# Reordering of the split-precision matmuls in the transposed GEMM helper and the first feed-forward slabs, with removal of an unused pad tile and an unused mode

A Trainium2 kernel in Tile, reviewed for correctness before it was run.

## The reference

~~~python
import math
import jax, jax.numpy as jnp
from jax import lax
import numpy as np
D_MODEL = 2048
BATCH = 1
SEQ = 256
DEPTH = 1
N_HEADS = 16
HEAD_DIM = 128
N_KV_HEADS = 4
KV_REP = N_HEADS // N_KV_HEADS
D_ATTN = N_HEADS * HEAD_DIM
D_KV = N_KV_HEADS * HEAD_DIM
IDX_HEADS = 8
IDX_DIM = 64
TOPK_MAX = 256
Q_BLOCK = 128
SGU_CHUNK = 128
SGU_GROUPS = 16
D_SGU = D_MODEL
SGU_GROUP_DIM = D_SGU // SGU_GROUPS
D_FF = 4 * D_MODEL
REL_BUCKETS = 32
REL_MAX_DIST = 128
EPS = 1e-6
N_BRANCHES = 2
COL_SIZES = (D_ATTN, D_KV, D_KV, IDX_HEADS * IDX_DIM, IDX_DIM, IDX_HEADS,
             D_SGU, D_SGU, D_MODEL, D_MODEL)
D_IN = 2 * D_ATTN // 2 + 2 * D_KV + IDX_HEADS * IDX_DIM + IDX_DIM + IDX_HEADS + 2 * D_SGU + N_BRANCHES * D_MODEL
kernel_name = "hybrid_dsa_sgu_gated_block"
def rms_norm(x, g):
    xf = x.astype(jnp.float32)
    y = xf * lax.rsqrt(jnp.mean(xf * xf, axis=-1, keepdims=True) + EPS)
    return (y * g.astype(jnp.float32)).astype(x.dtype)
def layer_norm(x, g, b):
    xf = x.astype(jnp.float32)
    mu = jnp.mean(xf, axis=-1, keepdims=True)
    var = jnp.mean(jnp.square(xf - mu), axis=-1, keepdims=True)
    y = (xf - mu) * lax.rsqrt(var + EPS)
    return (y * g.astype(jnp.float32) + b.astype(jnp.float32)).astype(x.dtype)
def rel_bucket(dist):
    n = jnp.maximum(dist, 0)
    max_exact = REL_BUCKETS // 2
    nf = jnp.maximum(n, 1).astype(jnp.float32)
    large = max_exact + (jnp.log(nf / max_exact) / math.log(REL_MAX_DIST / max_exact)
                         * (REL_BUCKETS - max_exact)).astype(jnp.int32)
    large = jnp.minimum(large, REL_BUCKETS - 1)
    return jnp.where(n < max_exact, n, large)
def sparse_attention(q, k, v, qi, ki, wi, rel_bias):
    B, T = q.shape[0], q.shape[1]
    L = k.shape[1]
    top_k = min(TOPK_MAX, L // 4)
    nb = T // Q_BLOCK
    def to_blocks(a):
        return a.reshape((B, nb, Q_BLOCK) + a.shape[2:]).swapaxes(0, 1)
    starts = jnp.arange(nb, dtype=jnp.int32) * Q_BLOCK
    key_pos = jnp.arange(L, dtype=jnp.int32)
    ki32 = ki.astype(jnp.float32)
    idx_scale = (IDX_HEADS ** -0.5) * (IDX_DIM ** -0.5)
    def block(args):
        qb, qib, wib, start = args
        q_pos = start + jnp.arange(Q_BLOCK, dtype=jnp.int32)
        s = jnp.einsum('bqhd,bsd->bqhs', qib.astype(jnp.float32), ki32)
        score = jnp.einsum('bqh,bqhs->bqs', wib.astype(jnp.float32) * idx_scale, jax.nn.relu(s))
        causal = key_pos[None, :] <= q_pos[:, None]
        score = jnp.where(causal[None], score, -jnp.inf)
        _, idx = lax.top_k(score, top_k)
        valid = idx <= q_pos[None, :, None]
        k_sel = jax.vmap(lambda kb, ib: kb[ib])(k, idx)
        v_sel = jax.vmap(lambda vb, ib: vb[ib])(v, idx)
        qg = qb.reshape(B, Q_BLOCK, N_KV_HEADS, KV_REP, HEAD_DIM)
        logits = jnp.einsum('bqgrd,bqngd->bqgrn', qg, k_sel).astype(jnp.float32) * (HEAD_DIM ** -0.5)
        bucket = rel_bucket(q_pos[None, :, None] - idx)
        bias = rel_bias[bucket].astype(jnp.float32)
        bias = bias.reshape(B, Q_BLOCK, top_k, N_KV_HEADS, KV_REP).transpose(0, 1, 3, 4, 2)
        logits = jnp.where(valid[:, :, None, None, :], logits + bias, -1e30)
        p = jax.nn.softmax(logits, axis=-1).astype(v.dtype)
        o = jnp.einsum('bqgrn,bqngd->bqgrd', p, v_sel)
        return o.reshape(B, Q_BLOCK, D_ATTN)
    out = lax.map(block, (to_blocks(q), to_blocks(qi), to_blocks(wi), starts))
    return out.swapaxes(0, 1).reshape(B, T, D_ATTN)
def spatial_gating(u, v, ln_g, ln_b, w_s, b_s):
    B, T = v.shape[0], v.shape[1]
    nc = T // SGU_CHUNK
    vn = layer_norm(v, ln_g, ln_b)
    vc = vn.reshape(B, nc, SGU_CHUNK, SGU_GROUPS, SGU_GROUP_DIM)
    mask = jnp.tril(jnp.ones((SGU_CHUNK, SGU_CHUNK), dtype=bool))
    ws = jnp.where(mask[None], w_s, jnp.zeros_like(w_s))
    mixed = jnp.einsum('gts,bcsgd->bctgd', ws, vc) + b_s.T[None, None, :, :, None]
    return u * mixed.reshape(B, T, D_SGU)
def setup_inputs(seed: int = 0) -> dict:
    key = jax.random.key(seed)
    ks = jax.random.split(key, 16)
    f32 = jnp.float32
    d_in = sum(COL_SIZES)
    x = jax.random.normal(ks[0], (BATCH, SEQ, D_MODEL), f32)
    rel_bias = 0.5 * jax.random.normal(ks[1], (REL_BUCKETS, N_HEADS), f32)
    norm1_g = 1.0 + 0.01 * jax.random.normal(ks[2], (DEPTH, D_MODEL), f32)
    w_in = jax.random.normal(ks[3], (DEPTH, D_MODEL, d_in), f32) * D_MODEL ** -0.5
    sgu_ln_g = 1.0 + 0.01 * jax.random.normal(ks[4], (DEPTH, D_SGU), f32)
    sgu_ln_b = 0.01 * jax.random.normal(ks[5], (DEPTH, D_SGU), f32)
    sgu_w = jax.random.normal(ks[6], (DEPTH, SGU_GROUPS, SGU_CHUNK, SGU_CHUNK), f32) * SGU_CHUNK ** -0.5
    sgu_b = 1.0 + 0.01 * jax.random.normal(ks[7], (DEPTH, SGU_GROUPS, SGU_CHUNK), f32)
    w_out = jax.random.normal(ks[8], (DEPTH, D_MODEL, D_MODEL), f32) * D_MODEL ** -0.5
    norm2_g = 1.0 + 0.01 * jax.random.normal(ks[9], (DEPTH, D_MODEL), f32)
    w_ff1 = jax.random.normal(ks[10], (DEPTH, D_MODEL, D_FF), f32) * D_MODEL ** -0.5
    w_ff2 = jax.random.normal(ks[11], (DEPTH, D_FF, D_MODEL), f32) * D_FF ** -0.5
    final_g = 1.0 + 0.01 * jax.random.normal(ks[12], (D_MODEL,), f32)
    return {"x": x, "rel_bias": rel_bias, "norm1_g": norm1_g, "w_in": w_in,
            "sgu_ln_g": sgu_ln_g, "sgu_ln_b": sgu_ln_b, "sgu_w": sgu_w, "sgu_b": sgu_b,
            "w_out": w_out, "norm2_g": norm2_g, "w_ff1": w_ff1, "w_ff2": w_ff2,
            "final_g": final_g}
def reference(x, rel_bias, norm1_g, w_in, sgu_ln_g, sgu_ln_b, sgu_w, sgu_b,
              w_out, norm2_g, w_ff1, w_ff2, final_g):
    B, T, _ = x.shape
    split_pts = [int(p) for p in np.cumsum(COL_SIZES)[:-1]]
    for l in range(DEPTH):
        h = rms_norm(x, norm1_g[l])
        proj = jnp.einsum('btd,dc->btc', h, w_in[l])
        q, k, v, qi, ki, wi, u_s, v_s, ga, gb = jnp.split(proj, split_pts, axis=-1)
        q = q.reshape(B, T, N_HEADS, HEAD_DIM)
        k = k.reshape(B, T, N_KV_HEADS, HEAD_DIM)
        v = v.reshape(B, T, N_KV_HEADS, HEAD_DIM)
        qi = qi.reshape(B, T, IDX_HEADS, IDX_DIM)
        attn = sparse_attention(q, k, v, qi, ki, wi, rel_bias)
        sgu = spatial_gating(jax.nn.gelu(u_s), jax.nn.gelu(v_s),
                             sgu_ln_g[l], sgu_ln_b[l], sgu_w[l], sgu_b[l])
        merged = jax.nn.sigmoid(ga) * attn + jax.nn.sigmoid(gb) * sgu
        x = x + jnp.einsum('btc,cd->btd', merged, w_out[l])
        h2 = rms_norm(x, norm2_g[l])
        ff = jnp.square(jax.nn.relu(jnp.einsum('btd,df->btf', h2, w_ff1[l])))
        x = x + jnp.einsum('btf,fd->btd', ff, w_ff2[l])
    return rms_norm(x, final_g)
_first_inputs = setup_inputs
def setup_inputs(seed=0):
    import zlib
    import numpy as np
    out = dict(_first_inputs(seed))
    spreads = {}
    factors = {}
    for name, (base, spread) in spreads.items():
        noise = np.random.default_rng([zlib.crc32(name.encode()), seed]).standard_normal(out[name].shape)
        drawn = base * np.exp(spread * noise) if base else spread * noise
        out[name] = __import__('jax').numpy.asarray(drawn.astype(out[name].dtype))
    for name, factor in factors.items():
        out[name] = (out[name] * factor).astype(out[name].dtype)
    return out
_narrow_inputs = setup_inputs
def setup_inputs(seed=0):
    out = dict(_narrow_inputs(seed))
    wider = {'norm1_g': 5.01,
     'sgu_ln_g': 12.0,
     'sgu_ln_b': 12.0,
     'sgu_b': 12.0,
     'norm2_g': 7.29,
     'final_g': 6.55}
    for name, times in wider.items():
        mean = out[name].mean()
        out[name] = (mean + times * (out[name] - mean)).astype(out[name].dtype)
    return out
_drawn_inputs = setup_inputs
def setup_inputs(seed=0):
    import zlib
    import numpy as np
    out = dict(_drawn_inputs(seed))
    spreads = {}
    factors = {}
    for name, (base, spread) in spreads.items():
        noise = np.random.default_rng([zlib.crc32(name.encode()), seed]).standard_normal(out[name].shape)
        drawn = base * np.exp(spread * noise) if base else spread * noise
        out[name] = __import__('jax').numpy.asarray(drawn.astype(out[name].dtype))
    for name, factor in factors.items():
        out[name] = (out[name] * factor).astype(out[name].dtype)
    return out
~~~

## The kernel before

This version passed the check below.

~~~python
from collections import deque
from contextlib import ExitStack
import numpy as np
import concourse.bass as bass
import concourse.tile as tile
from concourse import mybir
from concourse.masks import make_identity
from concourse._compat import with_exitstack
F32 = mybir.dt.float32
F32R = mybir.dt.float32r
AF = mybir.ActivationFunctionType
ALU = mybir.AluOpType
AX = mybir.AxisListType
P = 128
T = 256
NB = T // P
D = 2048
KT = D // P
H = 16
DH = 128
G = 4
REP = H // G
NI = 8
DI = 64
DFF = 8192
NH = 2
FH = DFF // P // NH
TOPK = 64
EPS = 1e-6
CW = 512
NC = D // CW
KH = KT // 2
NEG = -1e30
FILL = -1e38
TAKEN = -3e38
ATT_SCALE = DH ** -0.5
IDX_SCALE = (NI ** -0.5) * (DI ** -0.5)
TW = 384
@with_exitstack
def hybrid_block(ctx: ExitStack, tc: tile.TileContext, xT, x_nat, w_qk, w_ki, w_k, w_v, w_q, w_vs, w_u, w_g, w_o, w_1, w_2,
                 sgu_wT, sgu_b, g1T, g2T, gf, ln_g, ln_b, rel, onehot, out):
    nc = tc.nc
    const = ctx.enter_context(tc.tile_pool(name="const", bufs=1))
    wts = ctx.enter_context(tc.tile_pool(name="wts", bufs=3))
    big = ctx.enter_context(tc.tile_pool(name="big", bufs=7))
    sm = ctx.enter_context(tc.tile_pool(name="sm", bufs=2))
    pad = ctx.enter_context(tc.tile_pool(name="pad", bufs=1))
    padt = pad.tile([P, 256], F32, name="padt")
    nc.vector.memset(padt, 0.0)
    dram = ctx.enter_context(tc.tile_pool(name="dram", bufs=1, space=bass.MemoryType.DRAM))
    acc = ctx.enter_context(tc.tile_pool(name="acc", bufs=4, space=bass.MemoryType.PSUM))
    aux = ctx.enter_context(tc.tile_pool(name="aux", bufs=4, space=bass.MemoryType.PSUM))
    def bigtile(name, dtype=F32):
        return big.tile([P, 4096], dtype, tag="big", name=name)
    def pairtile(name):
        return bigtile(name, F32R).rearrange("p (k t) -> p k t", k=KH)
    def auxtile(name):
        return aux.tile([P, 512], F32, tag="aux", name=name)
    def worktile(name, dtype=F32):
        return sm.tile([P, 512], dtype, tag="work", name=name, bufs=9)
    def foldtile(name):
        return sm.tile([P, T], F32, tag="fold", name=name, bufs=4)
    todo = deque()
    def idle():
        pass
    def background(n=1):
        for _ in range(n):
            if todo:
                todo.popleft()()
    def drain():
        while todo:
            todo.popleft()()
    def split(dst_hi, dst_lo, src):
        nc.scalar.copy(dst_hi, src)
        nc.vector.tensor_sub(dst_lo, src, dst_hi.bitcast(F32))
    def split_scaled(dst_hi, dst_lo, src, scale):
        nc.scalar.activation(dst_hi, src, AF.Copy, scale=scale)
        nc.vector.scalar_tensor_tensor(dst_lo, src, scale, dst_hi.bitcast(F32), op0=ALU.mult, op1=ALU.subtract)
    def weights(src, unit=1024):
        n = src.shape[-1]
        raw = wts.tile([P, 2048], F32, tag="raw", name="raw")
        nc.sync.dma_start(raw[:, :n], src)
        for c in range(0, n, unit):
            m = min(unit, n - c)
            hi = wts.tile([P, 1024], F32R, tag="whi", name="whi")
            lo = wts.tile([P, 1024], F32R, tag="wlo", name="wlo")
            split(hi[:, :m], lo[:, :m], raw[:, c:c + m])
            yield hi, lo, m
    def mac_t(p, hi, lo, a, first, last, halves=True):
        if not halves:
            nc.tensor.matmul(p[:, :T], hi, a[:, :T], start=first, stop=False)
            nc.tensor.matmul(p[:, :T], hi, a[:, T:], start=False, stop=False)
            nc.tensor.matmul(p[:, :T], lo, a[:, :T], start=False, stop=last)
            return
        nc.tensor.matmul(p, hi, a, start=first, stop=False)
        nc.tensor.matmul(p[:, T:], lo, a[:, :T], start=False, stop=last)
    def gemm_t(srcs, act, width=P, p=None, halves=True):
        if p is None:
            p = acc.tile([P, 512], F32, tag="acc", name="pt")
        nk = sum(s.shape[-1] for s in srcs) // width
        k = 0
        for src in srcs:
            for hi, lo, m in weights(src, 8 * width):
                for j in range(m // width):
                    s = slice(j * width, (j + 1) * width)
                    mac_t(p[:width], hi[:, s], lo[:, s], act(k), k == 0, k == nk - 1, halves)
                    k += 1
                background()
        return p
    def gemm_n(srcs, act_hi, act_lo, nk, done=None):
        ps = [acc.tile([P, 512], F32, tag="acc", name="pn") for _ in range(NB)]
        k = 0
        for src in srcs:
            for hi, lo, m in weights(src):
                n = m // CW
                steps = [(j, b) for j in range(n) for b in range(NB)]
                if done and k + n == nk:
                    steps = [(j, b) for b in range(NB) for j in range(n)]
                for j, b in steps:
                    s = slice(j * CW, (j + 1) * CW)
                    kk = k + j
                    nc.tensor.matmul(ps[b], act_hi(kk, b), hi[:, s], start=(kk == 0), stop=False)
                    nc.tensor.matmul(ps[b], act_hi(kk, b), lo[:, s], start=False, stop=False)
                    nc.tensor.matmul(ps[b], act_lo(kk, b), hi[:, s], start=False, stop=(kk == nk - 1))
                    if done and kk == nk - 1:
                        done(b, ps[b])
                k += n
                background()
        return ps
    def fold(dst, p, scale=None, n=P):
        t = foldtile("fold")[:n]
        nc.scalar.copy(t, p[:n, T:])
        if scale is None:
            nc.vector.tensor_add(dst, p[:n, :T], t)
        else:
            nc.vector.tensor_add(t, p[:n, :T], t)
            nc.vector.tensor_mul(dst, t, scale[:n])
    def load(dst, src):
        tc.keep_in_program_order(nc.scalar.dma_start(dst, src))
    ones = const.tile([P, P], F32, name="ones")
    nc.vector.memset(ones, 1.0)
    mhalf = const.tile([P, NB], F32, name="mhalf")
    nc.scalar.activation(mhalf, ones[:, :NB], AF.Copy, scale=-0.5)
    g1 = const.tile([P, KT], F32, name="g1")
    g2 = const.tile([P, KT], F32, name="g2")
    load(g2, g2T)
    rb = const.tile([32, H], F32, name="rb")
    load(rb, rel)
    oh = const.tile([32, T], F32, name="oh")
    load(oh, onehot)
    xt = bigtile("xt")
    xp = [pairtile("xp") for _ in range(2)]
    def xa(k):
        return xp[k // KH][:, k % KH]
    def x_hi(k, b):
        return xa(k)[:, b * P:(b + 1) * P]
    def x_lo(k, b):
        return xa(k)[:, T + b * P:T + (b + 1) * P]
    def sum_squares(acc_t, src, first):
        if first:
            nc.gpsimd.tensor_tensor(acc_t, src, src, op=ALU.mult)
        else:
            t = foldtile("sq")
            nc.gpsimd.tensor_tensor(t, src, src, op=ALU.mult)
            nc.gpsimd.tensor_tensor(acc_t, acc_t, t, op=ALU.add)
    ident = const.tile([P, P], F32, name="ident")
    make_identity(nc, ident)
    sel = const.tile([DI, P], F32, name="sel")
    for j in range(2):
        nc.scalar.copy(sel[:, j * DI:(j + 1) * DI], ident[:DI, :DI])
    ss = const.tile([P, T], F32, name="ss")
    warm = auxtile("warm")
    for _ in range(9):
        nc.tensor.matmul(warm[:, :P], ones, ones, start=True, stop=True)
    groups = [(0, 1), (1, 1)] + [(k, 2) for k in range(2, KT, 2)]
    pq = [acc.tile([P, 512], F32, tag="acc", name="pq") for _ in range(4)]
    pq += [auxtile("pq") for _ in range(2)]
    SW = len(pq) * P
    for k0, n in groups:
        cs = slice(k0 * T, (k0 + n) * T)
        nc.sync.dma_start(xt[:, cs], xT[:, cs])
        if k0 == 0:
            nc.sync.dma_start(g1, g1T)
        for k in range(k0, k0 + n):
            s = xt[:, k * T:(k + 1) * T]
            split_scaled(xa(k)[:, :T], xa(k)[:, T:], s, g1[:, k:k + 1])
            sum_squares(ss, s, k == 0)
        k = k0
        for hi, lo, _ in weights(w_qk[:, k0 * SW:(k0 + n) * SW], SW):
            cols = [slice(i * P, (i + 1) * P) for i in range(len(pq))]
            for i, c in enumerate(cols):
                nc.tensor.matmul(pq[i], hi[:, c], xa(k), start=(k == 0), stop=False)
            for i, c in enumerate(cols):
                nc.tensor.matmul(pq[i][:, T:], lo[:, c], xa(k)[:, :T], start=False, stop=(k == KT - 1))
            k += 1
    misc = bigtile("misc")
    qiT = misc[:, 0:1024].rearrange("p (i t) -> p i t", i=4)
    kT = misc[:, 1024:2048].rearrange("p (g t) -> p g t", g=G)
    kiT = misc[:, 2048:2304]
    kw = misc[:72, 2304:2560]
    negm = misc[:, 2560:3072].rearrange("p (b s) -> p b s", b=NB)
    wi = misc[:, 3072:3088].rearrange("p (b i) -> p b i", b=NB)
    for i in range(4):
        fold(qiT[:, i], pq[i])
    hank = bigtile("hank")
    hankv = hank.rearrange("p (h s) -> p h s", h=H)
    def bias_table():
        p = auxtile("ptab")
        nc.tensor.matmul(p[:H, :T], rb, oh, start=True, stop=True)
        tab = worktile("tab")[:H, :TW]
        nc.vector.memset(tab, NEG)
        nc.vector.tensor_copy(tab[:, 127:127 + T], p[:H, :T])
        td = dram.tile([H, TW], F32, name="td")
        nc.scalar.dma_start(td, tab)
        nc.scalar.dma_start(hankv, bass.AP(tensor=td.tensor, offset=td.offset,
                                           ap=[[1, P], [TW, H], [1, T]]))
    def sums(t):
        p = auxtile("pss")
        for b in range(NB):
            nc.tensor.matmul(p[:, b:b + 1], t[:, b * P:(b + 1) * P], ones[:, :1], start=True, stop=True)
        return p[:, :NB]
    def mean_eps(t, name):
        r = const.tile([P, NB], F32, name=name)
        nc.vector.tensor_scalar(r, sums(t), 1.0 / D, EPS, op0=ALU.mult, op1=ALU.add)
        return r
    def root(r):
        nc.gpsimd.tensor_tensor(r, r, mhalf, op=ALU.pow)
        return r
    def across(r):
        p = auxtile("pbc")
        for b in range(NB):
            nc.tensor.matmul(p[:, b * P:(b + 1) * P], r[:, b:b + 1].to_broadcast([P, P]), ident,
                             start=True, stop=True)
        return p[:, :T]
    def row(r, name):
        bc = const.tile([P, T], F32, name=name)
        nc.scalar.copy(bc, across(r))
        return bc
    r1 = {}
    def norm1():
        r1["r"] = root(mean_eps(ss, "r1"))
        r1["s"] = const.tile([P, NB], F32, name="r1s")
        nc.vector.tensor_scalar(r1["s"], r1["r"], ATT_SCALE, None, op0=ALU.mult)
    def norm1_row():
        r1["bc"] = row(r1["r"], "r1bc")
    todo.append(idle)
    todo.append(bias_table)
    pk = gemm_t([w_ki], xa, 72, auxtile("pk"))
    def ki_fold():
        fold(kw, pk, r1["bc"], 72)
    def ki_spread():
        p = auxtile("pki")
        nc.tensor.matmul(p[:, :T], sel, kw[:DI], start=True, stop=True)
        nc.scalar.copy(kiT, p[:, :T])
        p = auxtile("pwi")
        for b in range(NB):
            o = p[:, b * NI:(b + 1) * NI]
            nc.tensor.matmul(o, kw[:, b * P:(b + 1) * P], ident[:72, DI:72], start=True, stop=True)
            nc.vector.tensor_scalar(wi[:, b], o, r1["r"][:, b:b + 1], IDX_SCALE, op0=ALU.mult, op1=ALU.mult)
    score = {}
    iq = {}
    def idx_parts():
        qh, ql, kk = worktile("iqh", F32R), worktile("iql", F32R), worktile("ikk", F32R)
        split(qh.rearrange("p (i t) -> p i t", i=4), ql.rearrange("p (i t) -> p i t", i=4), qiT[:, :, P:])
        split(kk[:, :T], kk[:, T:], kiT)
        iq["parts"] = qh, ql, kk
    def idx_dots(o, b, i, rows):
        if b == 0:
            nc.tensor.matmul(o, qiT[rows, i, :P], kiT[rows, :P], start=True, stop=True)
            return
        qh, ql, kk = iq["parts"]
        ts = slice(i * P, (i + 1) * P)
        nc.tensor.matmul(o, qh[rows, ts], kk[rows, :T], start=True, stop=False)
        nc.tensor.matmul(o, qh[rows, ts], kk[rows, T:], start=False, stop=False)
        nc.tensor.matmul(o, ql[rows, ts], kk[rows, :T], start=False, stop=True)
    def idx_heads(b, n):
        L = (b + 1) * P
        if n == 0:
            score[b] = sm.tile([P, T], F32, tag="score", name="score")
        sc = score[b][:, :L]
        for j in range(2):
            p = auxtile("pidx")
            rows = slice(j * DI, (j + 1) * DI)
            for i in range(2):
                idx_dots(p[:, i * L:(i + 1) * L], b, 2 * n + i, rows)
            t = worktile("irelu")
            nc.scalar.activation(t[:, :2 * L], p[:, :2 * L], AF.Relu)
            for i in range(2):
                h = 4 * n + 2 * i + j
                if h == 0:
                    nc.vector.tensor_scalar(sc, t[:, :L], wi[:, b, 0:1], None, op0=ALU.mult)
                else:
                    nc.vector.scalar_tensor_tensor(sc, t[:, i * L:(i + 1) * L], wi[:, b, h:h + 1], sc,
                                                   op0=ALU.mult, op1=ALU.add)
    def idx_causal(b):
        L = (b + 1) * P
        sc = score[b][:, :L]
        nc.gpsimd.affine_select(out=sc, in_=sc, pattern=[[-1, L]], compare_op=ALU.is_ge, fill=FILL,
                                base=b * P, channel_multiplier=1)
    def idx_top(b):
        L = (b + 1) * P
        sc = score[b][:, :L]
        m8 = sm.tile([P, 8], F32, tag="m8", name="m8")
        nc.vector.max(m8, sc)
        nc.vector.match_replace(sc, m8, sc, TAKEN)
    def idx_mask(b):
        L = (b + 1) * P
        nc.vector.tensor_scalar(negm[:, b, :L], score[b][:, :L], 0.5 * (FILL + TAKEN), NEG,
                                op0=ALU.is_gt, op1=ALU.mult)
    vh = const.tile([P, NB, CW], F32R, name="vh")
    vl = const.tile([P, NB, CW], F32R, name="vl")
    at = {}
    def parts(b, g):
        if b == 0:
            return
        qh, ql, kk = worktile("qh", F32R), worktile("ql", F32R), worktile("kk", F32R)
        split(qh.rearrange("p (r t) -> p r t", r=REP), ql.rearrange("p (r t) -> p r t", r=REP),
              qT[:, g * REP:(g + 1) * REP, b * P:(b + 1) * P])
        split(kk[:, :T], kk[:, T:], kT[:, g])
        at[g, "parts"] = qh, ql, kk
    def dots(o, b, g, r):
        if b == 0:
            nc.tensor.matmul(o, qT[:, g * REP + r, :P], kT[:, g, :P], start=True, stop=True)
            return
        qh, ql, kk = at[g, "parts"]
        rs = slice(r * P, (r + 1) * P)
        nc.tensor.matmul(o, qh[:, rs], kk[:, :T], start=True, stop=False)
        nc.tensor.matmul(o, qh[:, rs], kk[:, T:], start=False, stop=False)
        nc.tensor.matmul(o, ql[:, rs], kk[:, :T], start=False, stop=True)
    def logits(b, g):
        L = (b + 1) * P
        lg = sm.tile([P, REP, T], F32, tag="lg", name="lg", bufs=2)
        for hp in range(2):
            p = auxtile("plog")
            for j in range(2):
                dots(p[:, j * L:(j + 1) * L], b, g, hp * 2 + j)
            h0 = g * REP + hp * 2
            tb = bass.AP(tensor=hank.tensor, offset=hank.offset + h0 * T + L - 1,
                         ap=[list(hank.ap[0]), [T, 2], [-1, L]])
            nc.vector.scalar_tensor_tensor(lg[:, hp * 2:hp * 2 + 2, :L],
                                           p[:, :2 * L].rearrange("p (j s) -> p j s", j=2),
                                           r1["s"][:, b:b + 1], tb, op0=ALU.mult, op1=ALU.add)
        at[b, g] = lg
    def softmax(b, g):
        L = (b + 1) * P
        lg = at[b, g][:, :, :L]
        nc.vector.tensor_tensor(lg, lg, negm[:, b:b + 1, :L].to_broadcast([P, REP, L]), op=ALU.add)
        mx = sm.tile([P, 3, REP], F32, tag="mx", name="mx", bufs=4)
        nc.vector.tensor_reduce(mx[:, 0], lg, axis=AX.X, op=ALU.max, negate=True)
        for r in range(REP):
            nc.scalar.activation(lg[:, r], lg[:, r], AF.Exp, bias=mx[:, 0, r:r + 1],
                                 accum_out=mx[:, 1, r:r + 1])
        nc.vector.reciprocal(mx[:, 2], mx[:, 1])
        nc.gpsimd.tensor_tensor(lg, lg, mx[:, 2].unsqueeze(2).to_broadcast([P, REP, L]), op=ALU.mult)
    def probs_t(b, g):
        lg = at[b, g]
        for kb in range(b + 1):
            p = auxtile("ppt")
            for r in range(REP):
                nc.tensor.transpose(p[:, r * P:(r + 1) * P], lg[:, r, kb * P:(kb + 1) * P], ident)
            hi, lo = worktile("pth", F32R), worktile("ptl", F32R)
            split(hi, lo, p)
            at[b, g, kb] = hi, lo
    def pv(b, g):
        p = auxtile("ppv")
        for kb in range(b + 1):
            hi, lo = at[b, g, kb]
            cs = slice(g * DH, (g + 1) * DH)
            nc.tensor.matmul(p, vh[:, kb, cs], hi, start=(kb == 0), stop=False)
            nc.tensor.matmul(p, vh[:, kb, cs], lo, start=False, stop=False)
            nc.tensor.matmul(p, vl[:, kb, cs], hi, start=False, stop=(kb == b))
        nc.scalar.copy(attn[:, g * REP:(g + 1) * REP, b * P:(b + 1) * P], p.rearrange("p (r t) -> p r t", r=REP))
    todo.append(norm1)
    todo.append(norm1_row)
    todo.append(ki_fold)
    todo.append(idle)
    todo.append(ki_spread)
    todo.append(idx_parts)
    for b in range(NB):
        for i in range(2):
            todo.append(lambda b=b, i=i: idx_heads(b, i))
    for b in range(NB):
        todo.append(lambda b=b: idx_causal(b))
    for _ in range(TOPK // 8):
        for b in range(NB):
            todo.append(lambda b=b: idx_top(b))
    for b in range(NB):
        todo.append(lambda b=b: idx_mask(b))
    for g in range(2, G):
        p = gemm_t([w_k[g - 2]], xa)
        if g == 2:
            for i in range(2):
                fold(kT[:, i], pq[4 + i], r1["bc"])
        fold(kT[:, g], p, r1["bc"])
    ps = gemm_n([w_v[i] for i in range(4)], x_hi, x_lo, KT)
    for b in range(NB):
        t = worktile("v")
        nc.scalar.activation(t, ps[b], AF.Copy, scale=r1["r"][:, b:b + 1])
        split(vh[:, b], vl[:, b], t)
    stages = (parts, logits, softmax, probs_t, pv)
    units = [(b, g) for g in range(G) for b in range(NB)]
    steps = []
    for i in range(len(units) + len(stages) - 1):
        for s in reversed(range(len(stages))):
            if 0 <= i - s < len(units):
                steps.append((s, units[i - s]))
    qTt = bigtile("qT")
    qT = qTt.rearrange("p (h t) -> p h t", h=H)
    attnt = bigtile("attn")
    attn = attnt.rearrange("p (c t) -> p c t", c=KT)
    for h in range(H):
        fold(qT[:, h], gemm_t([w_q[h]], xa))
        while steps and (h == H - 1 or steps[0][1][1] < (h + 1) // REP):
            s, u = steps.pop(0)
            todo.append(lambda f=stages[s], u=u: f(*u))
    vst = bigtile("vs")
    vs = vst.rearrange("p (b d) -> p b d", b=NB)
    st = const.tile([P, NB, NC, 6], F32, name="st")
    for c in range(NC):
        ps = gemm_n([w_vs[c, i] for i in range(4)], x_hi, x_lo, KT)
        for b in range(NB):
            s = vs[:, b, c * CW:(c + 1) * CW]
            nc.scalar.activation(s, ps[b], AF.Gelu_apprx_tanh, scale=r1["r"][:, b:b + 1])
            nc.vector.bn_stats(st[:, b, c], s)
    drain()
    sgut = bigtile("sgu")
    wsT = sgut[:, :H * P].rearrange("p (g t) -> p g t", g=H)
    nc.scalar.dma_start(wsT, sgu_wT)
    bs = sgut[:, H * P:].rearrange("p (g t) -> p g t", g=H)
    nc.scalar.dma_start(sgut[:, H * P:], sgu_b.to_broadcast([P, H * P]))
    nc.gpsimd.affine_select(out=wsT, in_=wsT, pattern=[[0, H], [1, P]], compare_op=ALU.is_ge, fill=0.0,
                            base=0, channel_multiplier=-1)
    mv = const.tile([P, NB, 2], F32, name="mv")
    def ln_stats():
        for b in range(NB):
            nc.vector.bn_aggr(mv[:, b], st[:, b])
        rs = const.tile([P, NB], F32, name="rs")
        nc.vector.tensor_scalar(rs, mv[:, :, 1], EPS, None, op0=ALU.add)
        nc.gpsimd.tensor_tensor(rs, rs, mhalf[:, :NB], op=ALU.pow)
        r1["ln"] = rs
    lnt = bigtile("ln")
    nc.scalar.dma_start(lnt[:, :D], ln_g.to_broadcast([P, D]))
    nc.scalar.dma_start(lnt[:, D:], ln_b.to_broadcast([P, D]))
    def ln_chunk(c, b):
        s = vs[:, b, c * CW:(c + 1) * CW]
        nc.vector.scalar_tensor_tensor(s, s, mv[:, b, 0:1], lnt[:, c * CW:(c + 1) * CW],
                                       op0=ALU.subtract, op1=ALU.mult)
        nc.vector.scalar_tensor_tensor(s, s, r1["ln"][:, b:b + 1], lnt[:, D + c * CW:D + (c + 1) * CW],
                                       op0=ALU.mult, op1=ALU.add)
    todo.append(ln_stats)
    todo.append(idle)
    for c in range(NC):
        for b in range(NB):
            todo.append(lambda c=c, b=b: ln_chunk(c, b))
    ut = bigtile("u")
    u = ut.rearrange("p (c t) -> p c t", c=KT)
    def mix(c):
        p = auxtile("pmix")
        for b in range(NB):
            nc.tensor.matmul(p[:, b * P:(b + 1) * P], vs[:, b, c * P:(c + 1) * P], wsT[:, c], start=True, stop=True)
        t = foldtile("mix")
        nc.vector.tensor_tensor(t.rearrange("p (b t) -> p b t", b=NB), p[:, :T].rearrange("p (b t) -> p b t", b=NB),
                                bs[:, c:c + 1].to_broadcast([P, NB, P]), op=ALU.add)
        nc.gpsimd.tensor_tensor(u[:, c], u[:, c], t, op=ALU.mult)
    def folded(p):
        t = foldtile("z")
        fold(t, p, r1["bc"])
        return t
    for c in range(KT):
        t = folded(gemm_t([w_u[c]], xa))
        nc.scalar.activation(u[:, c], t, AF.Gelu_apprx_tanh)
        todo.append(lambda c=c: mix(c))
    mp = [pairtile("mp") for _ in range(2)]
    x1t = bigtile("x1")
    x1 = x1t.rearrange("p (b d) -> p b d", b=NB)
    nc.scalar.dma_start(x1t, x_nat)
    for c in range(KT):
        t = folded(gemm_t([w_g[c, 0]], xa))
        if c == 0:
            drain()
        nc.scalar.activation(t, t, AF.Sigmoid)
        nc.gpsimd.tensor_tensor(u[:, c], u[:, c], t, op=ALU.mult)
        t = folded(gemm_t([w_g[c, 1]], xa))
        nc.scalar.activation(t, t, AF.Sigmoid)
        nc.vector.tensor_mul(t, t, attn[:, c])
        nc.vector.tensor_add(t, t, u[:, c])
        m = mp[c // KH][:, c % KH]
        split(m[:, :T], m[:, T:], t)
    def ma(k):
        return mp[k // KH][:, k % KH]
    hp = [pairtile("hp") for _ in range(2)]
    def ha(k):
        return hp[k // KH][:, k % KH]
    sq = const.tile([P, 2, NB, NC], F32, name="sq")
    def columns(c):
        return slice(c * CW, (c + 1) * CW)
    def residual(c, b, p):
        nc.vector.tensor_add(x1[:, b, columns(c)], x1[:, b, columns(c)], p)
    def squares(i, c, b):
        t = worktile("sq")
        nc.scalar.activation(t, x1[:, b, columns(c)], AF.Square, accum_out=sq[:, i, b, c:c + 1])
    def root_mean(i, name, b0=0, n=NB):
        r = const.tile([P, n], F32, name=name)
        nc.vector.tensor_reduce(r, sq[:, i, b0:b0 + n], axis=AX.X, op=ALU.add)
        nc.vector.tensor_scalar(r, r, 1.0 / D, EPS, op0=ALU.mult, op1=ALU.add)
        nc.gpsimd.tensor_tensor(r, r, mhalf[:, :n], op=ALU.pow)
        return r
    def turn(c, i):
        p = auxtile("ph")
        for j in range(2):
            for b in range(NB):
                k = 4 * c + 2 * i + j
                nc.tensor.transpose(p[:, j * T + b * P:j * T + (b + 1) * P], x1[:, b, k * P:(k + 1) * P], ident)
        for j in range(2):
            k = 4 * c + 2 * i + j
            split_scaled(ha(k)[:, :T], ha(k)[:, T:], p[:, j * T:(j + 1) * T], g2[:, k:k + 1])
    def m_hi(k, b):
        return ma(k)[:, b * P:(b + 1) * P]
    def m_lo(k, b):
        return ma(k)[:, T + b * P:T + (b + 1) * P]
    for c in range(NC):
        ps = gemm_n([w_o[c, i] for i in range(4)], m_hi, m_lo, KT)
        for b in range(NB):
            residual(c, b, ps[b])
            squares(0, c, b)
        todo.append(idle)
        todo.append(lambda c=c: turn(c, 0))
        todo.append(lambda c=c: turn(c, 1))
    r2 = {}
    def norm2():
        r2["r"] = root_mean(0, "r2")
    def norm2_row():
        r2["bc"] = row(r2["r"], "r2bc")
    first = [acc.tile([P, 512], F32, tag="acc", name="pt") for _ in range(3)]
    slabs = [weights(w_1[c]) for c in range(3)]
    for i in range(2):
        for c in range(3):
            hi, lo, _ = next(slabs[c])
            for j in range(KH):
                k = i * KH + j
                s = slice(j * P, (j + 1) * P)
                mac_t(first[c], hi[:, s], lo[:, s], ha(k), k == 0, k == KT - 1)
            background()
    todo.append(norm2)
    todo.append(idle)
    todo.append(norm2_row)
    gfb = None
    for half in range(NH):
        fp = [pairtile("fp") for _ in range(4)]
        def fa(k):
            return fp[k // KH][:, k % KH]
        def f_hi(k, b):
            return fa(k)[:, b * P:(b + 1) * P]
        def f_lo(k, b):
            return fa(k)[:, T + b * P:T + (b + 1) * P]
        def squared(f, p):
            t = foldtile("z")
            nc.scalar.copy(t, p[:, T:])
            nc.vector.tensor_add(t, p[:, :T], t)
            nc.vector.scalar_tensor_tensor(t, t, 0.0, r2["bc"], op0=ALU.max, op1=ALU.mult)
            nc.gpsimd.tensor_tensor(t, t, t, op=ALU.mult)
            split(fa(f)[:, :T], fa(f)[:, T:], t)
        held = []
        for f in range(FH):
            p = first[f] if half == 0 and f < 3 else gemm_t([w_1[half * FH + f]], ha)
            held.append((f, p))
            if f == 2 and half == 0:
                while "bc" not in r2:
                    background()
            if "bc" in r2:
                for h in held:
                    squared(*h)
                held.clear()
        if half == NH - 1:
            gfb = bigtile("gfb")[:, :D]
            nc.scalar.dma_start(gfb, gf.to_broadcast([P, D]))
        def finish(b, p, c):
            residual(c, b, p)
            if half < NH - 1:
                return
            squares(1, c, b)
            if c < NC - 1:
                nc.gpsimd.tensor_tensor(x1[:, b, columns(c)], x1[:, b, columns(c)], gfb[:, columns(c)], op=ALU.mult)
                return
            r = root_mean(1, f"r3{b}", b, 1)
            nc.vector.scalar_tensor_tensor(x1[:, b, columns(c)], x1[:, b, columns(c)], r, gfb[:, columns(c)],
                                           op0=ALU.mult, op1=ALU.mult)
            nc.scalar.activation(x1[:, b, columns(0)], x1[:, b, columns(0)], AF.Copy, scale=r)
            m = slice(CW, 3 * CW)
            nc.vector.tensor_scalar(x1[:, b, m], x1[:, b, m], r, None, op0=ALU.mult)
            tc.keep_in_program_order(nc.scalar.dma_start(out[:, b * D:b * D + CW], x1[:, b, columns(0)]))
            tc.keep_in_program_order(nc.sync.dma_start(out[:, b * D + 3 * CW:(b + 1) * D], x1[:, b, columns(3)]))
            tc.keep_in_program_order(nc.sync.dma_start(out[:, b * D + CW:b * D + 3 * CW], x1[:, b, m]))
        for c in range(NC):
            gemm_n([w_2[half, c, i] for i in range(FH // 4)], f_hi, f_lo, FH, lambda b, p, c=c: finish(b, p, c))
def _buckets(n):
    d = np.arange(n)
    big = 16 + (np.log(np.maximum(d, 1) / 16.0) / np.log(128 / 16.0) * 16).astype(np.int64)
    return np.where(d < 16, d, np.minimum(big, 31))
def _layout(x, rel_bias, norm1_g, w_in, sgu_ln_g, sgu_ln_b, sgu_w, sgu_b, w_out, norm2_g, w_ff1, w_ff2, final_g):
    x = np.asarray(x)[0]
    w = np.asarray(w_in)[0]
    def columns(m):
        nk = m.shape[0] // P
        m = m.reshape(nk // KT, KT, P, m.shape[1] // P, P)
        return m.transpose(3, 0, 2, 1, 4).reshape(m.shape[3], nk // KT, P, KT * P)
    def rows(m):
        nk, nch = m.shape[0] // P, m.shape[1] // CW
        m = m.reshape(nk // 4, 4, P, nch, CW)
        return m.transpose(3, 0, 2, 1, 4).reshape(nch, nk // 4, P, 4 * CW)
    def tiled(m):
        return m.reshape(KT, P, m.shape[1]).transpose(1, 0, 2).reshape(P, KT * m.shape[1])
    q, k, v, qi, kw, rest = np.split(w, [2048, 2560, 3072, 3584, 3656], axis=1)
    u_s, v_s, ga, gb = np.split(rest, 4, axis=1)
    w2 = np.asarray(w_ff2)[0].reshape(NH, DFF // NH, D)
    a = {
        "xT": tiled(x.T),
        "x_nat": x.reshape(NB, P, D).transpose(1, 0, 2).reshape(P, NB * D),
        "w_qk": tiled(np.concatenate([qi, k[:, :2 * DH]], axis=1)),
        "w_ki": tiled(kw),
        "w_k": columns(k[:, 2 * DH:])[:, 0],
        "w_v": rows(v)[0],
        "w_q": columns(q)[:, 0],
        "w_vs": rows(v_s),
        "w_u": columns(u_s)[:, 0],
        "w_g": np.concatenate([columns(gb), columns(ga)], axis=1),
        "w_o": rows(np.asarray(w_out)[0]),
        "w_1": columns(np.asarray(w_ff1)[0])[:, 0],
        "w_2": np.stack([rows(w2[i]) for i in range(NH)]),
        "sgu_wT": np.asarray(sgu_w)[0].transpose(2, 0, 1),
        "sgu_b": np.asarray(sgu_b)[0].reshape(1, H * P),
        "g1T": np.asarray(norm1_g)[0].reshape(KT, P).T,
        "g2T": np.asarray(norm2_g)[0].reshape(KT, P).T,
        "gf": np.asarray(final_g).reshape(1, D),
        "ln_g": np.asarray(sgu_ln_g),
        "ln_b": np.asarray(sgu_ln_b),
        "rel": np.asarray(rel_bias),
        "onehot": (np.arange(32)[:, None] == _buckets(T)[None]).astype(np.float32),
    }
    return {n: np.ascontiguousarray(v) for n, v in a.items()}
def kernel(**inputs):
    import concourse.bacc as _bacc
    from concourse.bass_utils import run_bass_kernel_spmd as _run
    nc = _bacc.Bacc("TRN2", target_bir_lowering=False, num_devices=1)
    arrays, args = {}, []
    for name, a in _layout(**inputs).items():
        arrays[f"in_{name}_dram"] = a
        args.append(nc.dram_tensor(f"in_{name}_dram", a.shape, mybir.dt.from_np(a.dtype), kind="ExternalInput").ap())
    args.append(nc.dram_tensor("out_0_dram", (P, KT * T), F32, kind="ExternalOutput").ap())
    with tile.TileContext(nc) as tc:
        hybrid_block(tc, *args)
    r = _run(nc, [arrays], core_ids=[0])
    y = np.asarray(r.results[0]["out_0_dram"]).reshape(P, NB, D)
    return np.ascontiguousarray(y.transpose(1, 0, 2)).reshape(1, T, D)
~~~

## The change

The transposed GEMM now issues all high-part matmuls of a weight slab first and the low-part corrections afterwards, so the tensor engine can start on the rounded weights while the vector engine still computes the residues. The three interleaved slabs that open the feed-forward block get the same order within each half slab. The `halves` mode, which no caller used, and the 1 KiB pad tile are dropped, and the number of background steps per GEMM stays the same.

~~~diff
--- before.py
+++ after.py
@@ -43,11 +43,8 @@
     const = ctx.enter_context(tc.tile_pool(name="const", bufs=1))
     wts = ctx.enter_context(tc.tile_pool(name="wts", bufs=3))
     big = ctx.enter_context(tc.tile_pool(name="big", bufs=7))
     sm = ctx.enter_context(tc.tile_pool(name="sm", bufs=2))
-    pad = ctx.enter_context(tc.tile_pool(name="pad", bufs=1))
-    padt = pad.tile([P, 256], F32, name="padt")
-    nc.vector.memset(padt, 0.0)
     dram = ctx.enter_context(tc.tile_pool(name="dram", bufs=1, space=bass.MemoryType.DRAM))
     acc = ctx.enter_context(tc.tile_pool(name="acc", bufs=4, space=bass.MemoryType.PSUM))
     aux = ctx.enter_context(tc.tile_pool(name="aux", bufs=4, space=bass.MemoryType.PSUM))
     def bigtile(name, dtype=F32):
@@ -85,28 +82,23 @@
             hi = wts.tile([P, 1024], F32R, tag="whi", name="whi")
             lo = wts.tile([P, 1024], F32R, tag="wlo", name="wlo")
             split(hi[:, :m], lo[:, :m], raw[:, c:c + m])
             yield hi, lo, m
-    def mac_t(p, hi, lo, a, first, last, halves=True):
-        if not halves:
-            nc.tensor.matmul(p[:, :T], hi, a[:, :T], start=first, stop=False)
-            nc.tensor.matmul(p[:, :T], hi, a[:, T:], start=False, stop=False)
-            nc.tensor.matmul(p[:, :T], lo, a[:, :T], start=False, stop=last)
-            return
-        nc.tensor.matmul(p, hi, a, start=first, stop=False)
-        nc.tensor.matmul(p[:, T:], lo, a[:, :T], start=False, stop=last)
-    def gemm_t(srcs, act, width=P, p=None, halves=True):
+    def gemm_t(srcs, act, width=P, p=None):
         if p is None:
             p = acc.tile([P, 512], F32, tag="acc", name="pt")
         nk = sum(s.shape[-1] for s in srcs) // width
         k = 0
         for src in srcs:
-            for hi, lo, m in weights(src, 8 * width):
-                for j in range(m // width):
-                    s = slice(j * width, (j + 1) * width)
-                    mac_t(p[:width], hi[:, s], lo[:, s], act(k), k == 0, k == nk - 1, halves)
-                    k += 1
-                background()
+            blocks = [(hi[:, j * width:(j + 1) * width], lo[:, j * width:(j + 1) * width])
+                      for hi, lo, m in weights(src, 8 * width) for j in range(m // width)]
+            for j, (hi, _) in enumerate(blocks):
+                nc.tensor.matmul(p[:width], hi, act(k + j), start=(k + j == 0), stop=False)
+            background()
+            for j, (_, lo) in enumerate(blocks):
+                nc.tensor.matmul(p[:width, T:], lo, act(k + j)[:, :T], start=False, stop=(k + j == nk - 1))
+            background()
+            k += len(blocks)
         return p
     def gemm_n(srcs, act_hi, act_lo, nk, done=None):
         ps = [acc.tile([P, 512], F32, tag="acc", name="pn") for _ in range(NB)]
         k = 0
@@ -537,10 +529,12 @@
         for c in range(3):
             hi, lo, _ = next(slabs[c])
             for j in range(KH):
                 k = i * KH + j
-                s = slice(j * P, (j + 1) * P)
-                mac_t(first[c], hi[:, s], lo[:, s], ha(k), k == 0, k == KT - 1)
+                nc.tensor.matmul(first[c], hi[:, j * P:(j + 1) * P], ha(k), start=(k == 0), stop=False)
+            for j in range(KH):
+                k = i * KH + j
+                nc.tensor.matmul(first[c][:, T:], lo[:, j * P:(j + 1) * P], ha(k)[:, :T], start=False, stop=(k == KT - 1))
             background()
     todo.append(norm2)
     todo.append(idle)
     todo.append(norm2_row)
~~~

## The check

The check is the build for the chip, then a run in the instruction-level simulator with its race detector on. The run must end, and the outputs must be finite and agree with the reference within bounds. The ways it can end:

A. it passes
B. a data race: two accesses to the same memory (SBUF, PSUM or DRAM) that nothing orders, a PSUM bank conflict among them
C. a semaphore race: a wait that different increments can meet, or an increment or clear that is not ordered with a wait and can change what the wait sees
D. deadlock or hang: instructions wait on each other for ever, whether the build finds the cycle, the simulator stops, or the run times out
E. NaN or inf turns up in an output or on the way
F. wrong values: finite, but they differ from the reference by more than the check allows
G. a read of memory that was never written or still holds another tile's data, or an access out of bounds
H. the build refuses the kernel: no space, an operand or instruction that the hardware rules do not allow, or a check of the builder such as low-precision accumulation
I. the chip stops the program with an error

## The review, before the run

**Weight slots, the least trusted place.** `blocks = [...]` exhausts `weights(src, 8 * width)` before any matmul is emitted, so several `whi`/`wlo` tiles are live at once. Every caller passes one source. For width 128 a source has 2048 columns and the unit is 1024, which gives two chunks. For `w_ki` it has 16 × 72 = 1152 columns and the unit is 576, again two chunks.

Two `whi`, two `wlo` and one `raw` are therefore live against `bufs=3`. The next GEMM's first chunk takes the third slot. Its second chunk waits for the previous GEMM's first chunk, whose readers all come earlier in program order. No tile waits on work behind itself, so there is no slot cycle. A source of four chunks would have exceeded the pool, but none exists.

**First feed-forward slabs.** `slabs` still holds three generators, with three `raw` tiles against three slots. Each `next(slabs[c])` yields one 1024-column chunk, and it is consumed before the next `next`. Only the order of the 8 + 8 matmuls changes.

**PSUM accumulation.** The high loop writes all 512 columns with `start=(k + j == 0)`, so the clear happens once, on the first matmul in the bank. The low loop writes `p[:width, T:]` with `start=False`, onto columns the high matmuls have already written, so it adds. The Trainium skill's PSUM page says a first-flag matmul clears the whole bank's written bits over its quadrants; nothing later in the group sets that flag.

The last low matmul carries `stop=(k + j == nk - 1)`. Columns `[:T]` never see a stop of their own, which was also true in `mac_t`. `fold` and `squared` read the bank after the group in program order, and Tile orders those reads. Background matmuls between the two loops go to other `aux` tiles, never to the open tile.

**Background sequence.** `gemm_t` used to call `background()` once per chunk, which is two calls. It still makes two, one after each loop, so the position in `todo` at each return is unchanged.
- During `w_ki`, `idle` and then `bias_table` run. The `aux` tiles are `pq[4]`, `pq[5]`, `pk` and `ptab`, exactly four.
- During the `g == 2` GEMM, `norm1` and `norm1_row` run, so `r1["bc"]` exists before the folds that use it.
- In the first feed-forward slabs, the three calls at `i == 0` run `idle`, `turn(3, 0)` and `turn(3, 1)`. `ha(12)` to `ha(15)` are written before `i == 1` reads them.
- `mix(c)` is still appended after `u[:, c]` is written, and `drain()` still precedes the first gating multiply.

**Indices.** `blocks` is flat over both chunks, so `j` runs 0 to 15 and `act(k + j)` names the right activation tile. `hi` and `lo` are already sliced to `width` columns, and `p[:width]` becomes 72 rows for `w_ki`. The comprehension's loop names do not leak into the later loops.

**Pad and dead mode.** `padt` was only memset and nothing read it. Removing it frees 1 KiB per partition and adds no tile. No call passes `halves=False`, and both uses of `mac_t` are replaced.

**Numerics.** The products are the same three: high × high in `[:T]`, and high × low plus low × high in `[T:]`. The order of sums in `[:T]` is unchanged. Only the small correction half is summed in another order, which can change a final result by at most an occasional last-bit rounding. Top-k input `kw` sees the same tiny effect, and `qiT` comes from the unchanged `pq` loop. A flipped selection is very unlikely.

**Races.** All tiles come from pools and all dependencies are visible to Tile. The raw access patterns over `td` and `hank` are untouched.

Chances: A 93%, B 1%, C 0.5%, D 2%, E 0.5%, F 1.5%, G 0.5%, H 0.7%, I 0.3%.

Forecast: A

## The result

The version passed the check. It also gave the right result on a Trainium2 chip.

## An earlier try

An earlier version of this change was refused by the build:

~~~text
ValueError: Not enough space for pool "pad" with 2 kb per partition, max_allocated=0 in MemoryType.SB. There was 1.34375 kb per partition left
  Pool allocated at kernel.py:47
  line 651, in kernel: hybrid_block(tc, *args)
~~~

From that version to this one:

~~~diff
--- before.py
+++ after.py
@@ -44,9 +44,6 @@
     wts = ctx.enter_context(tc.tile_pool(name="wts", bufs=3))
     big = ctx.enter_context(tc.tile_pool(name="big", bufs=7))
     sm = ctx.enter_context(tc.tile_pool(name="sm", bufs=2))
-    pad = ctx.enter_context(tc.tile_pool(name="pad", bufs=1))
-    padt = pad.tile([P, 512], F32, name="padt")
-    nc.vector.memset(padt, 0.0)
     dram = ctx.enter_context(tc.tile_pool(name="dram", bufs=1, space=bass.MemoryType.DRAM))
     acc = ctx.enter_context(tc.tile_pool(name="acc", bufs=4, space=bass.MemoryType.PSUM))
     aux = ctx.enter_context(tc.tile_pool(name="aux", bufs=4, space=bass.MemoryType.PSUM))
@@ -86,26 +83,21 @@
             lo = wts.tile([P, 1024], F32R, tag="wlo", name="wlo")
             split(hi[:, :m], lo[:, :m], raw[:, c:c + m])
             yield hi, lo, m
-    def mac_t(p, hi, lo, a, first, last, halves=True):
-        if not halves:
-            nc.tensor.matmul(p[:, :T], hi, a[:, :T], start=first, stop=False)
-            nc.tensor.matmul(p[:, :T], hi, a[:, T:], start=False, stop=False)
-            nc.tensor.matmul(p[:, :T], lo, a[:, :T], start=False, stop=last)
-            return
-        nc.tensor.matmul(p, hi, a, start=first, stop=False)
-        nc.tensor.matmul(p[:, T:], lo, a[:, :T], start=False, stop=last)
-    def gemm_t(srcs, act, width=P, p=None, halves=True):
+    def gemm_t(srcs, act, width=P, p=None):
         if p is None:
             p = acc.tile([P, 512], F32, tag="acc", name="pt")
         nk = sum(s.shape[-1] for s in srcs) // width
         k = 0
         for src in srcs:
-            for hi, lo, m in weights(src, 8 * width):
-                for j in range(m // width):
-                    s = slice(j * width, (j + 1) * width)
-                    mac_t(p[:width], hi[:, s], lo[:, s], act(k), k == 0, k == nk - 1, halves)
-                    k += 1
-                background()
+            blocks = [(hi[:, j * width:(j + 1) * width], lo[:, j * width:(j + 1) * width])
+                      for hi, lo, m in weights(src, 8 * width) for j in range(m // width)]
+            for j, (hi, _) in enumerate(blocks):
+                nc.tensor.matmul(p[:width], hi, act(k + j), start=(k + j == 0), stop=False)
+            background()
+            for j, (_, lo) in enumerate(blocks):
+                nc.tensor.matmul(p[:width, T:], lo, act(k + j)[:, :T], start=False, stop=(k + j == nk - 1))
+            background()
+            k += len(blocks)
         return p
     def gemm_n(srcs, act_hi, act_lo, nk, done=None):
         ps = [acc.tile([P, 512], F32, tag="acc", name="pn") for _ in range(NB)]
@@ -538,8 +530,10 @@
             hi, lo, _ = next(slabs[c])
             for j in range(KH):
                 k = i * KH + j
-                s = slice(j * P, (j + 1) * P)
-                mac_t(first[c], hi[:, s], lo[:, s], ha(k), k == 0, k == KT - 1)
+                nc.tensor.matmul(first[c], hi[:, j * P:(j + 1) * P], ha(k), start=(k == 0), stop=False)
+            for j in range(KH):
+                k = i * KH + j
+                nc.tensor.matmul(first[c][:, T:], lo[:, j * P:(j + 1) * P], ha(k)[:, :T], start=False, stop=(k == KT - 1))
             background()
     todo.append(norm2)
     todo.append(idle)
~~~

## Which parts matter

Each of these was run through the same check:

- the change without its part at lines 89 to 97 (from `def mac_t(p, hi, lo, a, first, last, halves=True):`) of the kernel before: passed the check

## Why

The change moves matmuls within accumulation groups and holds more weight tiles at once. The check passed with the race detector on, and a Trainium2 chip gave the right result.

**Weight slots.** `blocks = [...]` runs `weights(src, 8 * width)` to its end before the first matmul is issued.
- Each `gemm_t` call passes one source. It has 2048 columns in chunks of 1024, or 1152 in chunks of 576 for `w_ki`, so two `whi` and two `wlo` tiles are live.
- The pool is `tile_pool(name="wts", bufs=3)`. The first chunk of the next call takes the third slot. Its second chunk waits for the earlier call's first chunk, whose readers stand earlier in the code.
- With four chunks per source, the fourth `whi` and `wlo` writes would have had to wait for matmuls that stand after them in the code. Whether the scheduler could issue those matmuls first, or the build would find a deadlock, was not run.

**Accumulation.** The high loop writes all of `p[:width]`, with `start=(k + j == 0)` true on one matmul only. The low loop then adds into `p[:width, T:]` with `start=False`. The Trainium skill's PSUM page says that a first-flag matmul clears the written bits of the whole bank in its quadrants. On the chip, low products issued ahead of that start would have been overwritten, and those corrections lost (not run). Background work between the two loops goes to other `aux` tiles, each padded to its own bank.

**Background steps.** `gemm_t` made two `background()` calls before, one per chunk. It makes two now, one per loop.
- The `w_ki` call runs `idle` and `bias_table`, and the `g == 2` call runs `norm1` and `norm1_row`. So `r1["bc"]` exists when `fold(kT[:, i], pq[4 + i], r1["bc"])` asks for it.
- With one call per GEMM, the `g == 2` call would have reached only `bias_table`. The lookup would then have failed while the kernel was built (not run).

**First feed-forward slabs.** Here only the eight-plus-eight order inside one chunk changes, and the `background()` call per half slab stays.
- At `i == 0` these calls run `idle`, `turn(3, 0)` and `turn(3, 1)`. They write `ha(12)` to `ha(15)` before `i == 1` reads them.
- Gathering both chunks first, as `gemm_t` now does, would have put those reads ahead of their writes (not run). If done for all three slabs at once, it would also have wanted six `whi` tiles from three slots.

**Numerics.** The products are the same. Columns `[:T]` are summed in the same order; only the small correction half is summed in another order. The outputs stayed within the bound.

**The earlier try.** It asked for a 2 KiB `pad` pool with 1.34375 KiB left, and the build refused it. That version still had the interleaved `mac_t` loop, so the refusal concerns SBUF space and not the new order. The version before the change held a 1 KiB pad, which fits in that remainder. This version has no pad, and its new order adds no pool, tag or `bufs`.

**What the evidence does not settle.** The run with lines 89 to 97 kept also passed. Nothing calls `mac_t` or passes `halves` after the change, so this shows only that deleting the function and that argument is inert. No run separates the reorder in `gemm_t` from the one in the first slabs. Whether the new order is faster is not shown.

## On a chip

A Trainium2 chip gave the right result, so agreement with the reference is not left open for that run. The Trainium skill's PSUM page says that an accumulation-flag mistake gives wrong numbers and no error, which makes that comparison the useful evidence. No chip timing is shown, so the speed of the new order stays open.

## The review in hindsight

The review forecast A, and that was right. The deciding step was the slot count: "Two `whi`, two `wlo` and one `raw` are therefore live against `bufs=3`", followed by placing the next call's second chunk after the readers it waits for. It named this the least trusted place and found the chunk count at which the live tiles would exceed the pool.

It also counted the background steps through to `r1["bc"]` and to `ha(12)` to `ha(15)`. In this kernel a helper's number of `background()` calls decides what has been written by the time it returns, so that count was needed. The accumulation argument rested on the one `start` per bank and holds as written. No real flaw stands out.

## What to carry to other kernels

When a loop over a weight generator becomes a list that is used afterwards, count the tiles the list keeps alive against `bufs`, and check that any wait for a slot points to a reader earlier in the code. When matmuls of one PSUM group are reordered, check that the single start still comes first in its bank. If the helper also drives a queue of background work, count its calls before and after the change. A small unused tile can decide whether the build has room, as the refused 2 KiB pad showed.
